# A change to a kernel

A Trainium2 kernel in raw Bass. Each change is traced through the code before it is run; then its result is given, and at the end why.

## The inputs

From the reference program:

~~~python
D_MODEL = 1024
BATCH = 1
SEQ = 128
DEPTH = 2
DEC_BATCH = 1
DEC_SEQ = 256
PAST_LEN = 128
GRID_W = 64
HEAD_DIM = 64
NA_HEADS = 4
NA_WIN_H = 8
NA_WIN_W = 16
MLA_HEADS = 6
MLA_Q_RANK = 256
MLA_KV_RANK = 128
MLA_NOPE_DIM = 64
MLA_ROPE_DIM = 32
MLA_V_DIM = 64
MLA_QK_DIM = MLA_NOPE_DIM + MLA_ROPE_DIM
SWA_HEADS = 6
SWA_KV_HEADS = 2
SWA_WINDOW = 128
ROPE_BASE = 10000.0
Q_BLOCK = 128
N_EXPERTS = 16
N_EXPERT_GROUPS = 4
EXPERTS_PER_GROUP = N_EXPERTS // N_EXPERT_GROUPS
TOP_K = 2
D_EXPERT = 512
RMS_EPS = 1e-6
N_MOD = 6
NA_IN = 3 * NA_HEADS * HEAD_DIM
MLA_IN = MLA_Q_RANK + MLA_KV_RANK + MLA_ROPE_DIM
SWA_IN = (SWA_HEADS + 2 * SWA_KV_HEADS) * HEAD_DIM
IN_WIDTH = NA_IN + MLA_IN + SWA_IN
MIX_WIDTH = NA_HEADS * HEAD_DIM + MLA_HEADS * MLA_V_DIM + SWA_HEADS * HEAD_DIM
kernel_name = "hybrid_prefix_flow_trunk_step"
~~~

The reference program's inputs, by name, type and shape:

~~~text
x_prompt: float32 [1, 128, 1024]
x_sample: float32 [1, 256, 1024]
c: float32 [1, 1024]
cache_na_k: float32 [1, 2, 128, 4, 64]
cache_na_v: float32 [1, 2, 128, 4, 64]
cache_mla_ckv: float32 [1, 2, 128, 128]
cache_mla_kpe: float32 [1, 2, 128, 32]
cache_swa_k: float32 [1, 2, 128, 2, 64]
cache_swa_v: float32 [1, 2, 128, 2, 64]
c_ctx: float32 [1024]
w_ada: float32 [2, 1024, 6144]
b_ada: float32 [2, 6144]
g_attn: float32 [2, 1024]
w_in: float32 [2, 1024, 1824]
g_mla_q: float32 [2, 256]
w_mla_qb: float32 [2, 256, 576]
g_mla_kv: float32 [2, 128]
w_mla_kvb: float32 [2, 128, 768]
na_rpb: float32 [2, 4, 15, 31]
swa_sink: float32 [2, 6]
w_out: float32 [2, 1024, 1024]
g_ffn: float32 [2, 1024]
w_router: float32 [1024, 16]
b_router: float32 [16]
w_gate: float32 [2, 16, 1024, 512]
w_up: float32 [2, 16, 1024, 512]
w_down: float32 [2, 16, 512, 1024]
g_final: float32 [1024]
~~~

## The kernel

This version passes the check below. Parts that the changes do not touch are left out, as marked.

~~~python
from contextlib import ExitStack
import numpy as np
import concourse.bass as bass
from concourse import mybir
F32 = mybir.dt.float32
F32R = mybir.dt.float32r
BF16 = mybir.dt.bfloat16
I32 = mybir.dt.int32
ALU = mybir.AluOpType
ACT = mybir.ActivationFunctionType
AX = mybir.AxisListType
P = 128
# ... lines 13 to 28 left out
NE, NG, EPG, TOPK = 16, 4, 4, 2
# ... lines 30 to 37 left out
BIG = 2048.0
TW = 2 * GW - 1
DRS = 2 * GR - 1
SLOTS = 6
CW = 4096
N_ADA, N_IN, N_OUT = 12, 4, 2
PASSES = NT
MOE_CH = 3 * NE
# ... lines 46 to 58 left out
LAYER_AT = [0, MOE_AT[0] + MOE_CH]
assert all((a + b) % SLOTS == 0 for a, b in zip(MOE_AT, LAYER_AT)) and LAYER_AT[1] % SLOTS == 0
# ... lines 61 to 70 left out
def constants():
# ... lines 72 to 111 left out
    put("before", np.tile((e[None, :] < e[:, None]).astype(np.float32).reshape(1, 16), (P, 1)))
    put("tokid", i[:, None] + P * np.arange(NT)[None, :] - BIG)
# ... lines 114 to 156 left out
        before = {busy[k] for k in taken if busy[k] is not None}
# ... lines 158 to 174 left out
PIECES = 2 * NT
def norm_no(l, which):
    return 2 * l + which
def squares_before(l, which):
    return (PIECES + KT) * l + PIECES * which
def roots_before(l, which):
    return 4 * l + 3 * which
def build(nc, A, C_dram, O):
    with ExitStack() as ctx:
        def sb(name, shape, dt=F32):
            return ctx.enter_context(nc.sbuf_tensor(name, shape, dt))
        def both(name, shape):
            with ExitStack() as first:
                plain = first.enter_context(nc.sbuf_tensor(name, shape, F32))
            return plain, sb(name + "_r", shape, F32R)
        def sem(name):
            return ctx.enter_context(nc.semaphore(name))
        ring, ring_r = zip(*(both(f"ring{i}", [P, CW]) for i in range(SLOTS)))
        cst = sb("cst", [P, KEPT_W])
        zT = sb("zT", [P, KT, T])
        hT = sb("hT", [P, KT, T])
        vT = sb("vT", [P, 2, P])
        modT = sb("modT", [P, DEPTH, 48, 2])
        gain = sb("gain", [P, 2, KT, 2])
        sil = sb("sil", [P, 3, 16])
        sil32 = sb("sil32", [P, KT, 32])
        arow = sb("arow", [P, 512])
        identb = sb("identb", [P, P], BF16)
        swab = sb("swab", [P, 2 * TS], BF16)
        sinks = sb("sinks", [P, DEPTH, SH])
        ns = sb("ns", [P, 6, NT])
        st = sb("st", [P, 4, 6, 2])
        nsink = sb("nsink", [P, DEPTH, 3, 2])
        wr = sb("wr", [P, KT, NE])
# ... lines 209 to 216 stand in the diff
        wkvb = sb("wkvb", [P, MH * (ND + VD)])
        WORK = 16384
        work, work_r = both("work", [P, WORK])
        at = [0]
        def carve(n, base=None, src=work):
            if base is not None:
                at[0] = base
            a = at[0]
            at[0] += n
            assert at[0] <= WORK, at[0]
            return src[:, a:a + n]
        def c3(v, a):
            return v.rearrange("p (a b) -> p a b", a=a)
        xrows = c3(carve(NT * D, 0), NT)
        vecs = c3(carve(2 * P), 2)
        swaf = carve(2 * TS)
        qna = c3(carve(2 * T, 0), 2)
        kna = c3(carve(2 * TK), 2)
        vna = c3(carve(4 * NAH * HD), 4)
        kpeT = carve(TK)
        mq = c3(carve(MH * T), MH)
        mk = c3(carve(MH * TK), MH)
        mv = c3(carve(4 * MH * VD), 4)
        swq = c3(carve(3 * T), 3)
        swk = carve(TK)
        swv = c3(carve(4 * SKV * HD), 4)
        bm_at = at[0]
        bm = c3(carve(2 * NAH * TS), 2 * NAH)
        pr_at = at[0]
        pr5 = c3(carve(5 * T), 5)
        pr = [pr5[:, 0], pr5[:, 1], pr5[:, 2], pr5[:, 3], pr5[:, 4], kpeT[:, 0:T]]
        sq_sum, sq_new = pr5[:, 0], [pr5[:, 1], pr5[:, 2]]
        pt = [c3(wqb[:].rearrange("p k n -> p (k n)")[:, 0:2 * T], 2), c3(wkvb[:, 0:2 * T], 2)]
        cnk = carve(NAH * HD, bm_at)
# ... lines 251 to 333 left out
        s_oneh = sem("s_oneh")
        s_slotp = sem("s_slotp")
        s_slot = sem("s_slot")
        s_gcol = sem("s_gcol")
        s_rest = sem("s_rest")
        s_g = [sem(f"s_g{i}") for i in range(2)]
        s_xt = sem("s_xt")
        s_xh = sem("s_xh")
        s_xs = sem("s_xs")
        s_hi = sem("s_hi")
        s_lo = sem("s_lo")
        s_hu = sem("s_hu")
        s_gd = sem("s_gd")
        s_gu = sem("s_gu")
        s_sg = sem("s_sg")
        s_a = sem("s_a")
        s_at = sem("s_at")
        s_ah = sem("s_ah")
        s_as = sem("s_as")
        s_y = sem("s_y")
        s_ys = sem("s_ys")
# ... lines 355 to 358 left out
        s_gf = {(l, p): [sem(f"s_g_{l}{p}{i}") for i in range(2)] for l in range(DEPTH) for p in range(1, PASSES)}
        s_scf = {(l, p): [sem(f"s_sc_{l}{p}{i}") for i in range(2)] for l in range(DEPTH) for p in range(1, PASSES)}
        s_further = sem("s_further")
        s_land = [sem(f"s_land{i}") for i in range(SLOTS)]
        s_land2 = [sem(f"s_landf{i}") for i in range(SLOTS)]
        s_fill = [sem(f"s_fill{b}") for b in range(NB)]
        s_evac = [sem(f"s_evac{b}") for b in range(NB)]
        def wait(eng, s, v):
            if isinstance(v, int) and v <= 0:
                return
            eng.wait_ge(s, v)
# ... lines 370 to 386 left out
            ins.then_inc(s_evac[JOB[j][0]], 1)
        def read_out(eng, j):
            eng.wait_ge(s_evac[JOB[j][0]], JOB[j][1] + 1)
        class Chain:
            def __init__(self, eng, s):
                self.eng, self.s, self.n = eng, s, 0
            def __call__(self, ins):
                self.n += 1
                ins.then_inc(self.s, 1)
                self.eng.wait_ge(self.s, self.n)
        def landed(l, k):
            slot, n = k % SLOTS, LAYER_AT[l] + k
            more = sum(parts - 1 for l2 in range(l + 1) for name, parts in PARTS.items()
                       for at_ in [STREAM[l2].index(name)] if at_ % SLOTS == slot and LAYER_AT[l2] + at_ <= n)
            return slot, 16 * (n // SLOTS + 1 + more)
        def arrived(eng, l, name):
            slot, v = landed(l, STREAM[l].index(name))
            eng.wait_ge(s_land[slot], v)
            return ring[slot][:]
        def sel(cond):
            return slice(TP, T) if cond == 0 else slice(0, TP)
        def further_passes(eng, most, run, skip, p=1):
            with eng.If(most > P * p):
                run(p)
                if p + 1 < PASSES:
                    further_passes(eng, most, run, skip, p + 1)
            with eng.Else():
                skip(p, PASSES - p)
        block = ctx.enter_context(nc.Block())
        def place(e_half, kind):
            pos = 3 * (1 + e_half) - 1 + kind
            return pos % SLOTS, pos // SLOTS
        def moe_land(l, p, slot, use):
# ... lines 420 to 426 stand in the diff
            if isinstance(e, int) and e in (0, NE):
                return first + (kind if e == 0 else MOE_CH - 1)
            return 3 * e - 1 + kind + first
        def gathers(l, p):
            return (s_g, [l * k for k in G_PASS]) if p == 0 else (s_gf[l, p], [0, 0])
        def scatters(l, p):
            return (s_sc, l * SC_PASS) if p == 0 else (s_scf[l, p], 0)
        def last_reader(l, k):
            kind, *x = STREAM[l][k]
            if kind == "ada":
                return (l, f"A{x[0]}{x[1]}")
            return (l, {"in": ("nak1", "nav2", "swv2", "swq2"), "out": ("op3", "op7")}[kind][x[0]])
        def ring_after_experts(sp, slot, n):
            s, back = ((s_gu, 1), (s_y, 2), (s_gd, 0), (s_gu, 0), (s_y, 1), (s_y, 0))[slot]
            sp.wait_ge(s, n * NE - back)
        wg_d = A["w_gate"].rearrange("l e (p k) n -> l e p (k n)", p=P)
        wu_d = A["w_up"].rearrange("l e (p k) n -> l e p (k n)", p=P)
        wd_d = A["w_down"].rearrange("l e (p k) n -> l e p (k n)", p=P)
        @block.sync
        def _(sp):
            sp.dma_start(cst[:], C_dram[:, 0:KEPT_W]).then_inc(s_const, 16)
            row = 0
            for name, n in (("b_ada", DEPTH * 48), ("g_attn", DEPTH * KT), ("g_ffn", DEPTH * KT)):
                sp.dma_start(vecs[row:row + n, 0, :], A[name].rearrange("l (j p) -> (l j) p", p=P)).then_inc(s_vec, 16)
                row += n
            sp.dma_start(vecs[0:8, 1, :], A["c"].rearrange("o (j p) -> (o j) p", p=P)).then_inc(s_vec, 16)
            sp.dma_start(vecs[8:16, 1, :], A["c_ctx"].rearrange("(j p) -> j p", p=P)).then_inc(s_vec, 16)
            sp.dma_start(vecs[16:24, 1, :], A["g_final"].rearrange("(j p) -> j p", p=P)).then_inc(s_vec, 16)
            sp.dma_start(vecs[24:28, 1, :], A["g_mla_q"].rearrange("l (j p) -> (l j) p", p=P)).then_inc(s_vec, 16)
            sp.dma_start(vecs[28:30, 1, :], A["g_mla_kv"]).then_inc(s_vec, 16)
            for t in range(NT):
                src = A["x_prompt"][0] if t == 0 else A["x_sample"][0, (t - 1) * P:t * P, :]
                sp.dma_start(xrows[:, t, :], src).then_inc(s_x[t], 16)
            def chunk(l, k, parts):
                slot = k % SLOTS
                if k >= SLOTS:
                    is_filled(sp, last_reader(l, k - SLOTS))
                elif l > 0:
                    if k == 4:
                        sp.wait_ge(s_yl[NT - 1], 16 * l)
                    ring_after_experts(sp, slot, PASSES * (l - 1) + 1)
# ... lines 468 to 500 left out
            for l in range(DEPTH):
# ... lines 502 to 512 left out
                def stream(p):
                    n = PASSES * l + p
                    def before(slot):
                        if p == 0:
                            is_filled(sp, last_reader(l, MOE_AT[l] - SLOTS + slot))
# ... lines 518 to 523 left out
                    def step(i, u):
                        e = 2 * i + 1 + u
                        for kind, (w, s, back) in enumerate(((wg_d, s_gd, 1), (wu_d, s_gu, 1), (wd_d, s_y, 2))):
                            slot, use = place(u, kind)
                            if isinstance(i, int) and i == 0 and use == 0:
                                before(slot)
                            elif isinstance(i, int) and i == 0:
                                sp.wait_ge((s_gd, s_gu)[slot], n * NE + 1)
                            else:
                                sp.wait_ge(s, e + n * NE - back)
                            load(l, p, slot, use, w, e - (kind == 2))
                    step(0, 0)
                    step(0, 1)
                    with sp.Fori(1, NE // 2 - 1) as i:
                        step(i, 0)
                        step(i, 1)
                    step(NE // 2 - 1, 0)
                    sp.wait_ge(s_gd, n * NE + NE - 1)
# ... lines 542 to 547 left out
                def skip_streams(p, many):
                    for s in s_land2:
                        wait(sp, s, 16 * (MOE_CH // SLOTS) * ((PASSES - 1) * l + p - 1))
                        for _ in range(many):
                            sp.sem_inc(s, 16 * MOE_CH // SLOTS)
# ... lines 553 to 562 left out
        def _(pe):
# ... lines 564 to 609 left out
            for l in range(DEPTH):
# ... lines 611 to 736 left out
                def values(i):
# ... lines 738 to 740 left out
                    if t == 0:
                        wait(pe, s_o, l * 8 + i // 3 - 1)
# ... lines 743 to 780 left out
                read_out(pe, (l, "router"))
                b = fill_begin((l, "routerT"))
                for t in range(NT):
                    last = turn_(b[:, t * P:(t + 1) * P], rlog[:, t * P:(t + 1) * P], ident)
                filled((l, "routerT"), last)
                for i in range(1, 2 * NT):
                    t, h = divmod(i, 2)
                    turn4((l, f"hr{t}{h}"), lambda k: hT[:, 4 * h + k, t * P:(t + 1) * P])
                for j in route[3:5]:
                    ada(j)
                pe.wait_ge(s_mask, l + 1)
                m = rw[:, 4, :].rearrange("p (t e) -> p t e", t=NT)
                b = fill_begin((l, "rank"))
                for t in range(NT):
                    for t2 in range(t):
                        mm(b[:, t * NE:(t + 1) * NE], ones, m[:, t2, :], start=(t2 == 0), stop=False)
                    last = mm(b[:, t * NE:(t + 1) * NE], cv("tri"), m[:, t, :], start=(t == 0), stop=True)
                filled((l, "rank"), last)
                for t in range(NT):
                    last = mm(banks[7][:, 0:NE], ones, m[:, t, :], start=(t == 0), stop=(t == NT - 1))
                last.then_inc(s_counted, 1)
                for j in route[5:]:
                    ada(j)
                for bk in range(NB):
                    pe.wait_ge(s_evac[bk], sum(JOB[j][0] == bk for j in LIST[:LIST.index((l, "y00") if l else (1, BETWEEN[0]))]))
                def experts(p):
                    n = PASSES * l + p
                    for q in range(NG):
                        pe.wait_ge(s_oneh, n * NG + q + 1)
                        for t in range(NT):
                            for e in range(EPG):
                                c = e * 4
                                last = mm(bS[q][:, c:c + 4], onehot[:, q % 2, t, e, :], vals[:, t, q * EPG + e, :],
                                          start=(t == 0 and e == 0), stop=(t == NT - 1), skip_group_check=True)
# ... lines 815 to 821 stand in the diff
                    def product(outs, x_hi, x_lo, slot, m, done):
                        nk = CW // 512 // len(outs)
                        hi, lo = (w.rearrange("p (k b n) -> p k b n", k=nk, n=512) for w in (w_hi[:, slot % 2, :], ring_r[slot][:]))
                        pe.wait_ge(s_hi, m + 1)
                        for half, b in enumerate(outs):
                            for k in range(nk):
                                mm(b[:], x_hi[:, k, :], hi[:, k, half, :], start=(k == 0), stop=False)
                                last = mm(b[:], x_lo[:, k, :], hi[:, k, half, :], start=False, stop=False)
                        last.then_inc(s_hu, 1)
                        pe.wait_ge(s_lo, m + 1)
                        for half, b in enumerate(outs):
                            for k in range(nk):
# ... lines 834 to 840 stand in the diff
                    def down(e, slot):
                        pe.wait_ge(s_as, n * NE + e + 1)
                        wait(pe, s_ys, n * NE + e)
                        product(bY, aT_hi, aT_lo, slot, chunk_no(l, p, e + 1, 2), s_y)
                    def turn_a(e):
                        pe.wait_ge(s_a, n * NE + e + 1)
                        for k in range(4):
                            last = turn_(bA[:, k * P:(k + 1) * P], sa[:, k::4], ident)
                        last.then_inc(s_at, 1)
                    g0, g1 = gathers(l, p)[1]
                    tokens(0, 0, g0 + 16)
                    pe.wait_ge(s_slot, NG * n + 3)
                    gate_up(0, (0, 1))
# ... lines 854 to 863 stand in the diff
                    step(0, 1)
# ... lines 865 to 883 stand in the diff
                        pe.wait_ge(s_ys, done * NE)
                    ada(j, 1)
                pe.wait_ge(s_ys, done * NE)
                for t in range(NT):
                    pe.wait_ge(s_ysum, l * NT + t + 1)
                    for h in range(2):
                        turn4((l, f"y{t}{h}"), lambda k: yl[:, t, 0, (4 * h + k) * P:(4 * h + k + 1) * P])
                    if t:
                        for h in range(2):
                            piece_sums(l + 1, t - 1, h)
                    for j in BETWEEN_ROWS if (l, t) == (0, 0) else []:
                        ada(j, 1)
                for h in range(2):
                    piece_sums(l + 1, NT - 1, h)
                for j in BETWEEN_SUMS if l == 0 else []:
                    ada(j, 1)
            spread("nfb", roots_before(DEPTH, 0) + 1)
            for h in range(2):
                if h == 0:
                    pe.wait_ge(s_hv, 4 * norm_no(DEPTH, 0) + 1)
                else:
                    read_out(pe, "nfb")
                for t in range(NT):
                    turn4(f"fo{t}{h}", lambda k: hT[:, 4 * h + k, t * P:(t + 1) * P])
        @block.scalar
        def _(act):
            A_ = nc.scalar.activation
            act.wait_ge(s_silx, 1)
            A_(sil[:, 1, :], sil[:, 0, :], ACT.Exp, scale=-1.0).then_inc(s_silx, 1)
            def copy(j, dst, n, rows=slice(0, P), scale=1.0):
                b = take(act, j)
                src = b[rows, 0:n]
                if len(dst.shape) == 3:
                    src = src.rearrange("p (a b) -> p a b", a=dst.shape[1])
# ... lines 918 to 947 left out
            for l in range(DEPTH):
# ... lines 949 to 1021 left out
                    if i >= 2:
                        act.wait_ge(s_pv, l * NS + i - 1)
                    take(act, (l, f"T{i}"))
                    evac((l, f"T{i}"), A_(pt[i % 2][:, :, 0:n], two_banks((l, f"T{i}"), n), ACT.Copy))
                act.wait_ge(s_qkv, l + 1)
                for i in range(NS + LAG_T):
                    for j in ada_in_step(i) if l == 0 else []:
                        ada_row(l, j)
                    if i >= LAG_T:
                        turned(i - LAG_T)
                    if i < NS:
                        exps(i)
                squares_behind_out(l)
                for j in route[0:3]:
                    ada_row(l, j)
                modulate(l, 1)
                copy((l, "router"), rlog, T)
                read_out(act, (l, "routerT"))
                A_(rw[:, 0, :], rw[:, 0, :], ACT.Exp, scale=-1.0).then_inc(s_rexp, 1)
                for t in range(NT):
                    copy((l, f"hr{t}0"), hrow[t][:, 0:512], 512)
                    copy((l, f"hr{t}1"), hrow[t][:, 512:1024], 512)
                    read_out(act, (l, f"hr{t}1"))
                    act.dma_start(hscr[t * P:(t + 1) * P, :], hrow[t]).then_inc(s_hscr, 16)
                for j in route[3:]:
                    ada_row(l, j)
                def experts(p):
                    n = PASSES * l + p
                    def upper(e, kind, slot, i=0, use=0):
                        m = chunk_no(l, p, e, kind)
                        s, v = moe_land(l, p, slot, use)
                        act.wait_ge(s, v + 16 * i)
                        if not (isinstance(e, int) and e == 0):
                            act.wait_ge(s_hu, m - 1)
# ... lines 1056 to 1062 stand in the diff
                    def silu(e):
                        act.wait_ge(s_gd, n * NE + e + 1)
                        wait(act, s_at, n * NE + e)
                        A_(sa, bG[:], ACT.Silu).then_inc(s_sg, 1)
                    def turned_upper(e):
                        act.wait_ge(s_at, n * NE + e + 1)
                        wait(act, s_y, n * NE + e)
                        A_(aT_hi, bA[:].rearrange("p (k s) -> p k s", k=4), ACT.Copy).then_inc(s_ah, 1)
                    def rows_out(e, par, stored):
                        act.wait_ge(s_y, n * NE + e + 1)
                        wait(act, scatters(l, p)[0][par], stored)
                        A_(ysb[:, par, 0:512], bY[0][:], ACT.Copy)
                        A_(ysb[:, par, 512:1024], bY[1][:], ACT.Copy).then_inc(s_ys, 1)
                    wait(act, s_y, n * NE)
                    upper(0, 0, 0)
                    upper(0, 1, 1)
                    tokens_upper(0)
                    upper(1, 0, place(0, 0)[0], 0, place(0, 0)[1])
                    silu(0)
                    tokens_upper(1)
                    upper(1, 1, place(0, 1)[0], 0, place(0, 1)[1])
                    turned_upper(0)
                    def step(i, u, last=False):
                        e = 2 * i + 1 + u
                        slot, use = place(u, 2)
                        upper(e, 2, slot, i, use)
                        silu(e)
# ... lines 1090 to 1099 stand in the diff
                    step(0, 1)
                    with act.Fori(1, NE // 2 - 1) as i:
# ... lines 1102 to 1115 stand in the diff
                act.wait_ge(s_sc[1], (l + 1) * SC_PASS)
                act.wait_ge(s_further, (PASSES - 1) * (l + 1))
                for t in range(NT):
                    act.dma_start(yl[:, t], yscr.rearrange("(k t p) d -> t p k d", k=TOPK, p=P)[t]).then_inc(s_yl[t], 16)
                for j in BETWEEN_LAST + BETWEEN_ROWS if l == 0 else []:
                    ada_row(1, j)
            piece_squares(lambda t, h: (DEPTH - 1, f"y{t}{h}"))
            for t in range(NT):
                copy(f"fo{t}0", xrows[:, t, 0:512], 512)
        @block.vector
        def _(v):
            tt, ts, stt, tc = (nc.vector.tensor_tensor, nc.vector.tensor_scalar, nc.vector.scalar_tensor_tensor,
                               nc.vector.tensor_copy)
            chain = Chain(v, s_chainv)
            v.wait_ge(s_const, 16)
            tc(identb[:], ident)
            v.wait_ge(s_swaf, 16)
            tc(swab[:], swaf)
            for name, i, n in (("vecA", 0, P), ("vecB", 1, 30)):
                b = take(v, name)
                evac(name, tc(vT[:, i, 0:n], b[:, 0:n]))
            read_out(v, "vecB")
            tc(sil[:, 0, :], vT[:, 1, 0:16]).then_inc(s_silx, 1)
            v.wait_ge(s_silx, 2)
            chain(ts(sil[:, 2, :], sil[:, 1, :], 1.0, None, ALU.add))
            chain(nc.vector.reciprocal(sil[:, 1, :], sil[:, 2, :]))
            nc.vector.memset(sil32[:, :, 2:32], 0.0)
            tt(sil32[:, :, 0:2].rearrange("p k c -> p c k"), sil[:, 0, :].rearrange("p (c k) -> p c k", c=2),
               sil[:, 1, :].rearrange("p (c k) -> p c k", c=2), ALU.mult).then_inc(s_sil, 1)
            for t in range(NT):
                b = take(v, f"x{t}0")
                evac(f"x{t}0", tc(zT[:, 0:4, t * P:(t + 1) * P], b[:].rearrange("p (a b) -> p a b", a=4)))
            read_out(v, "x20")
            read_out(v, "x21")
            def rsqrt(j, nfeat):
# ... lines 1151 to 1162 left out
                chain(ts(ns[:, 4, :].bitcast(I32), x.bitcast(I32), 1, None, ALU.logical_shift_right))
                ts(xh, x, -0.5, None, ALU.mult)
                chain(ts(y.bitcast(I32), ns[:, 4, :].bitcast(I32), -1.0, 1597463007.0, ALU.mult, ALU.add))
# ... lines 1166 to 1213 left out
            for l in range(DEPTH):
# ... lines 1215 to 1361 left out
                beaten(R[3], R[5], NT * NG)
                chain(ts(R[5], R[5], TOPK - 0.5, None, ALU.is_lt))
                chain(tt(R[6], R[3], R[5], ALU.mult))
                chain(nc.vector.tensor_reduce(R[7][:, 0:NT * NG], g4(R[6]), AX.X, ALU.add))
                beaten(R[7][:, 0:NT * NG], R[8][:, 0:NT * NG], NT)
                chain(ts(R[8][:, 0:NT * NG], R[8][:, 0:NT * NG], 0.5, None, ALU.is_lt))
                tt(g4(R[4]), g4(R[5]), R[8][:, 0:NT * NG].unsqueeze(2).to_broadcast([P, NT * NG, EPG]), ALU.mult)\
# ... lines 1369 to 1378 left out
                chain(tt(cmp1, spread4(R[4], "i"), before.unsqueeze(1).to_broadcast([P, NT * NG, EPG, EPG]), ALU.mult))
# ... lines 1380 to 1383 left out
                chain(tt(vals[:, :, :, 1], te(R[10]), tid, ALU.add))
                b = take(v, (l, "rank"))
                evac((l, "rank"), stt(rank, b[:, 0:NT * NE], 1.0, R[4], ALU.add, ALU.mult))
                for j in route[5:]:
                    ada(l, j)
                read_out(v, (l, "rank"))
                def experts(p):
                    n = PASSES * l + p
                    if p:
                        ts(rank, rank, -float(P), None, ALU.add).then_inc(s_rest, 1)
                        v.wait_ge(s_rest, (PASSES - 1) * l + p)
                        v.wait_ge(s_y, n * NE)
                        for k in range(2):
                            v.wait_ge(gathers(l, p - 1)[0][k], gathers(l, p - 1)[1][k] + G_PASS[k])
                            v.wait_ge(scatters(l, p - 1)[0][k], scatters(l, p - 1)[1] + SC_PASS)
                    rk = te(rank)
                    def slots(q):
                        v.wait_ge(s_slotp, NG * n + q + 1)
                        sl = bS[q][:, 0:4 * EPG].rearrange("p (e c) -> p e c", c=4)
                        c = slice(EPG * q, EPG * (q + 1))
                        ts(idxg[:, c], sl[:, :, 0], BIG, None, ALU.add)
                        ts(idxs[:, c], sl[:, :, 1], BIG, None, ALU.add)
                        nc.vector.tensor_reduce(gsl[:, c], sl[:, :, 2:4], AX.X, ALU.add).then_inc(s_slot, 1)
                    for q in range(NG):
                        if q >= 2:
                            slots(q - 2)
                        for t in range(NT):
                            ins = tt(onehot[:, q % 2, t], cv("iota").unsqueeze(1).to_broadcast([P, EPG, P]),
                                     rk[:, t, q * EPG:(q + 1) * EPG].unsqueeze(2).to_broadcast([P, EPG, P]), ALU.is_equal)
                        ins.then_inc(s_oneh, 1)
                    slots(NG - 2)
                    def rest(e, kind, slot):
                        m = chunk_no(l, p, e, kind)
# ... lines 1417 to 1423 stand in the diff
                        ins.then_inc(s_xs, 1)
                    def activate(e, par):
                        tc(gcol[:, par:par + 1], gsl[:, e:e + 1] if isinstance(e, int) else gsl[:, bass.ds(e, 1)]).then_inc(s_gcol, 1)
                        v.wait_ge(s_gcol, n * NE + e + 1)
                        v.wait_ge(s_gu, n * NE + e + 1)
                        v.wait_ge(s_sg, n * NE + e + 1)
                        stt(sa, bU[:], gcol[:, par:par + 1], sa, ALU.mult, ALU.mult).then_inc(s_a, 1)
                    def turned_rest(e):
                        v.wait_ge(s_ah, n * NE + e + 1)
                        tt(aT_lo, bA[:].rearrange("p (k s) -> p k s", k=4), aT_hi.bitcast(F32), ALU.subtract).then_inc(s_as, 1)
                    rest(0, 0, 0)
                    slots(NG - 1)
                    tokens_rest(0)
                    if p == 0:
                        v.wait_ge(s_counted, l + 1)
                        chain(nc.vector.tensor_reduce(cnt[:, 0:1], banks[7][:, 0:NE], AX.X, ALU.max))
                        tc(cnti[:, 0:1], cnt[:, 0:1]).then_inc(s_cnt, 1)
                    v.wait_ge(s_slot, NG * (n + 1))
                    rest(0, 1, 1)
                    activate(0, 0)
                    tokens_rest(1)
                    rest(1, 0, place(0, 0)[0])
                    turned_rest(0)
                    rest(1, 1, place(0, 1)[0])
                    def step(i, u, last=False):
# ... lines 1449 to 1457 stand in the diff
                    step(0, 0)
                    step(0, 1)
                    with v.Fori(1, NE // 2 - 1) as i:
# ... lines 1461 to 1473 stand in the diff
                def add_rows(t):
                    v.wait_ge(s_yl[t], 16 * (l + 1))
                    tt(yl[:, t, 0, :], yl[:, t, 0, :], yl[:, t, 1, :], ALU.add).then_inc(s_ysum, 1)
                for j in BETWEEN_LAST if l == 0 else []:
                    ada(1, j)
                add_rows(0)
                for t in range(NT):
                    cond = 1 if t == 0 else 0
                    for h in range(2):
                        if h and t + 1 < NT:
                            add_rows(t + 1)
                            for j in BETWEEN_ROWS if (l, t) == (0, 0) else []:
                                ada(1, j)
                        b = take(v, (l, f"y{t}{h}"))
                        for k in range(4):
                            x = zT[:, 4 * h + k, t * P:(t + 1) * P]
                            ins = stt(x, b[:, k * P:(k + 1) * P], modT[:, l, 40 + 4 * h + k, cond:cond + 1], x, ALU.mult, ALU.add)
                        evac((l, f"y{t}{h}"), ins)
                read_out(v, (l, "y21"))
            rsqrt((DEPTH, 0), D)
            normalise_last("nfb")
            for t in range(NT):
                b = take(v, f"fo{t}1")
                evac(f"fo{t}1", tc(xrows[:, t, 512:1024], b[:]))
        @block.gpsimd
        def _(g):
# ... lines 1500 to 1506 stand in the diff
            g.dma_start(brt[:], A["b_router"].rearrange("(o e) -> o e", o=1).to_broadcast([P, NE])).then_inc(s_bs, 16)
            g.dma_start(wr[:], A["w_router"].rearrange("(k p) e -> p k e", p=P)).then_inc(s_bs, 16)
            for i in range(DEPTH * NAH):
                g.dma_start(bpad[DRS * i:DRS * (i + 1), GW - NWW:GW + NWW - 1],
                            A["na_rpb"][i // NAH, i % NAH, NWH - GR:NWH + GR - 1, :]).then_inc(s_bp, 16)
            g.wait_ge(s_bp, 16 * DEPTH * NAH)
            nrow = DEPTH * NAH * DRS
            g.dma_start(bscr.rearrange("r (q c) -> r q c", q=GW), bpad[0:nrow, :].unsqueeze(1).to_broadcast([nrow, GW, TW]))\
                .then_inc(s_bscr, 16)
            for l in range(DEPTH):
                is_filled(g, "x21" if l == 0 else (l - 1, "y21"))
                if l == 0:
                    read_out(g, "vecB")
                chain(nc.gpsimd.memset(ckp[:, 0:ND], 0.0))
                for dst, src in ((cnk, A["cache_na_k"][0, l].rearrange("t h d -> t (h d)")), (cck, A["cache_mla_ckv"][0, l]),
                                 (csk, A["cache_swa_k"][0, l].rearrange("t h d -> t (h d)")), (ckp[:, ND:QKD], A["cache_mla_kpe"][0, l]),
                                 (vna[:, 3, :], A["cache_na_v"][0, l].rearrange("t h d -> t (h d)")),
                                 (swv[:, 3, :], A["cache_swa_v"][0, l].rearrange("t h d -> t (h d)"))):
                    g.dma_start(dst, src).then_inc(s_cache, 16)
                g.dma_start(wqb[:], A["w_mla_qb"][l].rearrange("(k p) n -> p k n", p=P)).then_inc(s_lat, 16)
                g.dma_start(wkvb[:], A["w_mla_kvb"][l]).then_inc(s_lat, 16)
                g.wait_ge(s_kr, l + 1)
                read_out(g, (l, "cache2"))
                nc.gpsimd.tensor_copy(mk[ND:QKD, :, :], kpeT[ND:QKD, :].unsqueeze(1).to_broadcast([RD, MH, TK])).then_inc(s_kpr, 1)
                read_out(g, (l, "rows2"))
                for name, src in (("new_na_k", rows_o[:, 0:2 * P]), ("new_mla_ckv", rows_o[:, 2 * P:3 * P]),
                                  ("new_swa_k", rows_o[:, 3 * P:4 * P]), ("new_mla_kpe", rows_o[:, 4 * P:4 * P + RD]),
                                  ("new_na_v", vna[:, 0, :]), ("new_swa_v", swv[:, 0, :])):
                    dst = O[name][0, l]
                    if len(dst.shape) == 3:
                        dst = dst.rearrange("t h d -> t (h d)")
                    g.dma_start(dst, src).then_inc(s_store, 16)
                g.wait_ge(s_bmd, 16 * GR * NAH * (l + 1))
                b3 = bm.rearrange("p h (r c) -> p (h r) c", c=GW)
                g.wait_ge(s_kpr, l + 1)
                nc.gpsimd.tensor_tensor(b3, b3, cv("colmask").unsqueeze(1).to_broadcast([P, 2 * NAH * GR, GW]), ALU.add)\
                    .then_inc(s_bm, 1)
                g.wait_ge(s_bs, 16 * 4)
                g.wait_ge(s_o, 8 * (l + 1))
                nc.gpsimd.memset(wr32[:, :, NE:32], 0.0).then_inc(s_wr, 1)
                nc.gpsimd.tensor_copy(wr32[:, :, 0:NE], wr[:]).then_inc(s_wr, 1)
                g.wait_ge(s_hscr, 16 * NT * (l + 1))
# ... lines 1549 to 1557 stand in the diff
                        if e < 2:
                            continue
                        g.wait_ge(s_ys, n * NE + e - 1)
                        g.indirect_dma_start(yscr, bass.IndirectOffsetOnAxis(ap=idxs[:, e - 2:e - 1], axis=0), ysb[:, e % 2, :], None,
                                             bounds_check=bound_y, oob_is_err=False).then_inc(scatters(l, p)[0][e % 2], 16)
                experts(0)
                g.wait_ge(s_cnt, l + 1)
                most = g.value_load(cnti[0:1, 0:1], min_val=0, max_val=T)
                def experts_and_scatters(p):
                    experts(p)
                    for k in range(2):
                        g.wait_ge(gathers(l, p)[0][k], G_PASS[k])
                        g.wait_ge(scatters(l, p)[0][k], SC_PASS)
                    g.sem_inc(s_further, 1)
                further_passes(g, most, experts_and_scatters, lambda p, many: g.sem_inc(s_further, many))
INS = ["x_prompt", "x_sample", "c", "cache_na_k", "cache_na_v", "cache_mla_ckv", "cache_mla_kpe", "cache_swa_k",
       "cache_swa_v", "c_ctx", "w_ada", "b_ada", "g_attn", "w_in", "g_mla_q", "w_mla_qb", "g_mla_kv", "w_mla_kvb", "na_rpb",
       "swa_sink", "w_out", "g_ffn", "w_router", "b_router", "w_gate", "w_up", "w_down", "g_final"]
OUTS = [("y_prompt", (1, TP, D)), ("y_sample", (1, TS, D)), ("new_na_k", (1, DEPTH, TP, NAH, HD)),
        ("new_na_v", (1, DEPTH, TP, NAH, HD)), ("new_mla_ckv", (1, DEPTH, TP, KR)), ("new_mla_kpe", (1, DEPTH, TP, RD)),
        ("new_swa_k", (1, DEPTH, TP, SKV, HD)), ("new_swa_v", (1, DEPTH, TP, SKV, HD))]
def kernel(**inputs):
    import numpy as _np
    import concourse.bacc as _bacc
    from concourse import mybir as _mybir
    from concourse.bass_utils import run_bass_kernel_spmd as _run
    nc = _bacc.Bacc("TRN2", target_bir_lowering=False, num_devices=1)
    arrays, args = {}, {}
    for name in INS:
        a = _np.ascontiguousarray(inputs[name])
        arrays[f"in_{name}"] = a
        args[name] = nc.dram_tensor(f"in_{name}", a.shape, _mybir.dt.from_np(a.dtype), kind="ExternalInput").ap()
    arrays["constants"] = constants()
    consts = nc.dram_tensor("constants", arrays["constants"].shape, F32, kind="ExternalInput").ap()
# ... lines 1592 to 1595 left out
~~~

## The check

Each version is built for the chip and then run in the instruction-level simulator with its race detector on. The run must end, and the outputs must be finite and agree with the reference within bounds. A version can fail by a data race, a semaphore race, a deadlock, NaN or inf, wrong values, a read of memory that it has not written, or a refusal by the build. The simulator fills memory that was never written with NaN and refuses most reads of bytes that still belong to an earlier tile.

## Change 1, to the kernel above

~~~diff
--- before.py
+++ after.py
@@ -209,8 +209,8 @@
         brt = sb("brt", [P, NE])
         cnt = sb("cnt", [P, 4])
         cnti = sb("cnti", [P, 2], I32)
-        idxg = sb("idxg", [P, NE + 1], I32)
-        idxs = sb("idxs", [P, NE + 1], I32)
+        idxg = sb("idxg", [P, NE], I32)
+        idxs = sb("idxs", [P, NE], I32)
         gsl = sb("gsl", [P, NE])
         gcol = sb("gcol", [P, 2])
         wqb = sb("wqb", [P, 2, MH * QKD])
@@ -420,7 +420,7 @@
             if p == 0:
                 return s_land[slot], landed(l, MOE_AT[l] + SLOTS * use + slot)[1]
             return s_land2[slot], 16 * ((MOE_CH // SLOTS) * ((PASSES - 1) * l + p - 1) + use + 1)
-        G_PASS = (16 * (NE // 2 + 1), 16 * (NE // 2))
+        G_PASS = (16 * (NE // 2), 16 * (NE // 2))
         SC_PASS = 16 * (NE // 2)
         def chunk_no(l, p, e, kind):
             first = MOE_CH * (PASSES * l + p)
@@ -815,7 +815,7 @@
                         last.then_inc(s_slotp, 1)
                     def tokens(e, par, land):
                         pe.wait_ge(gathers(l, p)[0][par], land)
-                        wait(pe, s_xs, n * (NE + 1) + e)
+                        wait(pe, s_xs, n * NE + e)
                         for k in range(KT):
                             last = turn_(bX[k // 4][:, (k % 4) * P:(k % 4 + 1) * P], grow[:, par, k::KT], ident)
                         last.then_inc(s_xt, 1)
@@ -834,7 +834,7 @@
                                 last = mm(b[:], x_hi[:, k, :], lo[:, k, half, :], start=False, stop=(k == nk - 1))
                         last.then_inc(done, 1)
                     def gate_up(e, slots):
-                        pe.wait_ge(s_xs, n * (NE + 1) + e + 1)
+                        pe.wait_ge(s_xs, n * NE + e + 1)
                         wait(pe, s_a, n * NE + e)
                         product([bG], xs_hi, xs_lo, slots[0], chunk_no(l, p, e, 0), s_gd)
                         product([bU], xs_hi, xs_lo, slots[1], chunk_no(l, p, e, 1), s_gu)
@@ -854,10 +854,11 @@
                     tokens(1, 1, g1 + 16)
                     pe.wait_ge(s_slot, NG * (n + 1))
                     turn_a(0)
-                    def step(i, u):
+                    def step(i, u, last=False):
                         e = 2 * i + 1 + u
                         gate_up(e, [place(u, kind)[0] for kind in range(2)])
-                        tokens(e + 1, u, (g0 if u == 0 else g1) + 16 * i + 32)
+                        if not last:
+                            tokens(e + 1, u, (g0 if u == 0 else g1) + 16 * i + 32)
                         down(e - 1, place(u, 2)[0])
                         turn_a(e)
                     step(0, 0)
@@ -865,19 +866,19 @@
                     with pe.Fori(1, NE // 2 - 1) as i:
                         step(i, 0)
                         step(i, 1)
-                    step(NE // 2 - 1, 0)
+                    step(NE // 2 - 1, 0, last=True)
                     down(NE - 1, SLOTS - 1)
                 experts(0)
                 pe.wait_ge(s_cnt, l + 1)
                 most = pe.value_load(cnti[0:1, 0:1], min_val=0, max_val=T)
                 def skip_experts(p, many):
                     pe.wait_ge(s_y, NE * (PASSES * l + p))
-                    for s, k in ((s_slotp, NG), (s_xt, NE + 1), (s_hu, MOE_CH), (s_gd, NE), (s_gu, NE), (s_at, NE),
+                    for s, k in ((s_slotp, NG), (s_xt, NE), (s_hu, MOE_CH), (s_gd, NE), (s_gu, NE), (s_at, NE),
                                  (s_y, NE)):
                         pe.sem_inc(s, many * k)
                 further_passes(pe, most, experts, skip_experts)
                 done = PASSES * (l + 1)
-                pe.wait_ge(s_xs, done * (NE + 1))
+                pe.wait_ge(s_xs, done * NE)
                 pe.wait_ge(s_as, done * NE)
                 for j in BETWEEN_LAST if l == 0 else []:
                     if JOB[1, j][0] == 5:
@@ -1056,7 +1057,7 @@
                             act.wait_ge(s_lo, m - 1)
                         A_(w_hi[:, slot % 2, :], ring[slot][:], ACT.Copy).then_inc(s_hi, 1)
                     def tokens_upper(e):
-                        act.wait_ge(s_xt, n * (NE + 1) + e + 1)
+                        act.wait_ge(s_xt, n * NE + e + 1)
                         wait(act, s_gu, n * NE + e)
                         A_(xs_hi[:, 0:4, :], bX[0][:].rearrange("p (k s) -> p k s", k=4), ACT.Copy)
                         A_(xs_hi[:, 4:8, :], bX[1][:].rearrange("p (k s) -> p k s", k=4), ACT.Copy).then_inc(s_xh, 1)
@@ -1090,10 +1091,11 @@
                         if not last:
                             slot, use = place(1 - u, 0)
                             upper(e + 1, 0, slot, i + u, use)
-                        tokens_upper(e + 1)
-                        if not last:
+                            tokens_upper(e + 1)
                             slot, use = place(1 - u, 1)
                             upper(e + 1, 1, slot, i + u, use)
+                        else:
+                            upper(NE, 2, SLOTS - 1, 0, NE // 2 - 1)
                         rows_out(e - 1, u, scatters(l, p)[1] + 16 * i)
                         turned_upper(e)
                     step(0, 0)
@@ -1102,14 +1104,13 @@
                         step(i, 0)
                         step(i, 1)
                     step(NE // 2 - 1, 0, last=True)
-                    upper(NE, 2, SLOTS - 1, 0, NE // 2 - 1)
                     rows_out(NE - 1, 1, scatters(l, p)[1] + SC_PASS - 16)
                 experts(0)
                 act.wait_ge(s_cnt, l + 1)
                 most = act.value_load(cnti[0:1, 0:1], min_val=0, max_val=T)
                 def skip_experts(p, many):
                     act.wait_ge(s_ys, NE * (PASSES * l + p))
-                    for s, k in ((s_xh, NE + 1), (s_hi, MOE_CH), (s_sg, NE), (s_ah, NE), (s_ys, NE)):
+                    for s, k in ((s_xh, NE), (s_hi, MOE_CH), (s_sg, NE), (s_ah, NE), (s_ys, NE)):
                         act.sem_inc(s, many * k)
                 further_passes(act, most, experts, skip_experts)
                 act.wait_ge(s_sc[0], (l + 1) * SC_PASS)
@@ -1417,7 +1418,7 @@
                         v.wait_ge(s_hi, m + 1)
                         tt(ring_r[slot][:], ring[slot][:], w_hi[:, slot % 2, :].bitcast(F32), ALU.subtract).then_inc(s_lo, 1)
                     def tokens_rest(e):
-                        v.wait_ge(s_xh, n * (NE + 1) + e + 1)
+                        v.wait_ge(s_xh, n * NE + e + 1)
                         for h in range(2):
                             ins = tt(xs_lo[:, 4 * h:4 * h + 4, :], bX[h][:].rearrange("p (k s) -> p k s", k=4),
                                      xs_hi[:, 4 * h:4 * h + 4, :].bitcast(F32), ALU.subtract)
@@ -1449,9 +1450,11 @@
                         e = 2 * i + 1 + u
                         rest(e, 2, place(u, 2)[0])
                         activate(e, 1 - u)
-                        tokens_rest(e + 1)
                         if not last:
+                            tokens_rest(e + 1)
                             rest(e + 1, 0, place(1 - u, 0)[0])
+                        else:
+                            rest(NE, 2, SLOTS - 1)
                         turned_rest(e)
                         if not last:
                             rest(e + 1, 1, place(1 - u, 1)[0])
@@ -1461,13 +1464,13 @@
                         step(i, 0)
                         step(i, 1)
                     step(NE // 2 - 1, 0, last=True)
-                    rest(NE, 2, SLOTS - 1)
                 experts(0)
                 v.wait_ge(s_cnt, l + 1)
                 most = v.value_load(cnti[0:1, 0:1], min_val=0, max_val=T)
                 def skip_experts(p, many):
                     v.wait_ge(s_lo, MOE_CH * (PASSES * l + p))
-                    for s, k in ((s_rest, 1), (s_oneh, NG), (s_slot, NG), (s_gcol, NE), (s_xs, NE + 1), (s_lo, MOE_CH),
+                    v.wait_ge(s_as, NE * (PASSES * l + p))
+                    for s, k in ((s_rest, 1), (s_oneh, NG), (s_slot, NG), (s_gcol, NE), (s_xs, NE), (s_lo, MOE_CH),
                                  (s_a, NE), (s_as, NE)):
                         v.sem_inc(s, many * k)
                 further_passes(v, most, experts, skip_experts)
@@ -1500,7 +1503,6 @@
             g.dma_start(swaf, C_dram[:, KEPT_W:CONST_W]).then_inc(s_swaf, 16)
             bound_h, bound_y = g.to_reg(T - 1), g.to_reg(TOPK * T - 1)
             chain = Chain(g, s_chainp)
-            nc.gpsimd.memset(idxg[:, NE:NE + 1], int(BIG))
             chain(nc.gpsimd.memset(bpad, 0.0))
             for l in range(DEPTH):
                 g.dma_start(sinks[:, l, :], A["swa_sink"][l:l + 1, :].to_broadcast([P, SH])).then_inc(s_bs, 16)
@@ -1549,9 +1551,9 @@
                 def experts(p):
                     n = PASSES * l + p
                     for e in range(-2, NE + 2):
-                        if e + 2 <= NE:
+                        if e + 2 < NE:
                             g.wait_ge(s_slot, NG * n + min((e + 2) // EPG, NG - 1) + 1)
-                            wait(g, s_xt, n * (NE + 1) + max(e + 1, 0))
+                            wait(g, s_xt, n * NE + max(e + 1, 0))
                             g.indirect_dma_start(grow[:, e % 2, :], None, hscr,
                                                  bass.IndirectOffsetOnAxis(ap=idxg[:, e + 2:e + 3], axis=0),
                                                  bounds_check=bound_h, oob_is_err=False).then_inc(gathers(l, p)[0][e % 2], 16)
~~~

### Trace

1. The hunks, in order.
- `idxg`, `idxs`: `[P, NE + 1]` becomes `[P, NE]`.
- `G_PASS`: (144, 128) becomes (128, 128), for `s_g` and `s_gf`.
- PE `tokens`, `gate_up`: the `s_xs` base is now `n * NE`.
- PE `step`: gains `last`, which drops `tokens(NE)`. This touches `bX`, `grow`, `s_xt`.
- PE skip and tail: `s_xt` step NE, `s_xs` wait `done * NE`.
- ACT `tokens_upper`: the `s_xt` base changes. The last step drops `tokens_upper(NE)` and moves `upper(NE, 2, 5, 0, 7)` ahead of `rows_out(14)` and `turned_upper(15)`. Skip `s_xh` is NE.
- DVE: the `s_xh` base changes. The last step drops `tokens_rest(NE)` and moves `rest(NE, 2, 5)` ahead of `turned_rest(15)`. The skip adds an `s_as` wait, and its `s_xs` step is NE.
- Pool: the memset of `idxg[:, NE]` is gone, the gather condition is `e + 2 < NE`, and the `s_xt` base changes.

2. Index bounds. Gathers read `idxg[:, e+2:e+3]` with e at most 13, so 15:16. Scatters read `idxs[:, e-2:e-1]` with e at most 17, so 15:16. `slots(q)` writes columns 4q to 4q+3, which covers 0 to 15. The removed memset wrote column 16 only, and it was not inside `chain(...)`, so no `s_chainp` count moves. Both tensors fit their uses.

3. Gather counts. Pool e from -2 to 13 gives 16 gathers, 8 on each parity: 128 and 128, equal to `G_PASS`. PE `tokens(0,0,g0+16)`, `tokens(1,1,g1+16)`. Step (0,0) asks for expert 2 at g0+32, the second even gather. Step (3,1) has e=8 and asks for expert 9 at g1+48+32=80, the fifth odd gather. Step (6,1) has e=14 and asks for expert 15 at 96+32=128, the eighth. Step (7,0) has `last=True` and asks for nothing. With g0 = `l * 128`, layer 1 starts at the true total. No wait asks for a 144 that never comes; DVE and Pool both read `G_PASS`.

4. Counts of `s_xt`, `s_xh`, `s_xs`. Each of `tokens`, `tokens_upper`, `tokens_rest` is called for 0, 1 and then e+1 for e=1..14: 16 calls. For pass n the base is 16n in every printed wait. Does any reuse wait lose its meaning? `tokens(e)` waits `s_xs >= 16n+e`, the previous read of `bX`. `tokens_upper(e)` waits `s_gu >= 16n+e`, the previous read of `xs_hi` and `xs_lo`. `gate_up(e)` waits `16n+e+1`. Pool's gather e+2 waits `s_xt >= 16n+e+1`, so `tokens(e)` has read that half of `grow`; at e=-2 and -1 it waits 16n, all of the previous pass. Each is exact.

5. Did the dropped dummy token step guard anything? `tokens_upper(16)` waited `s_gu` at 16(n+1). The next pass's `tokens_upper(0)` waits `s_gu` at its own 16n, the same value, so `xs_hi` stays protected. The next pass's `tokens(0)` waits `s_xs` at 16n, so `bX` does too. For `bS` banks, PE waits on `s_oneh`, and DVE first waits `s_y >= n * NE` plus gathers and scatters when p>0. `s_y` for expert 15 implies `s_as` 16 and `s_lo` 48, by the waits in `down` and `product`, and `s_xs` 16 by `gate_up(15)`. Covered.

6. Does moving chunk 47 on ACT close a cycle? `chunk_no` gives 44 and 45 for `gate_up(15)`, 46 for `down(14)`, 47 for `down(15)`. ACT in the last step runs: upper 46, `silu(15)`, upper 47, `rows_out(14)`, `turned_upper(15)`, `rows_out(15)`. Upper 47 waits:
- the landing in slot 5. SP loads after `sp.wait_ge(s_gd, n * NE + NE - 1)`, which is `gate(14)`, chunk 41, the former holder of slot 5. The load line itself is left out, but that printed wait needs nothing from ACT after this point.
- `s_hu >= 46`: the high part of chunk 45. PE needs `s_hi >= 46` and `s_lo >= 45` for it, both from the previous step, and `s_xs` 16 and `s_a` 15, also earlier.
- `s_lo >= 46`: `rest(15, 1)`, at the end of DVE's previous step.
None waits on `rows_out(14)` or `turned_upper(15)`.

7. DVE's last step: rest 46, `activate(15)`, rest 47, `turned_rest(15)`. `activate` waits `s_gu` 16 and `s_sg` 16; `silu(15)` precedes upper 47 on ACT, and `s_gu` needs only `s_lo` 46. Rest 47 waits `s_hi` 48, from upper 47, shown free in step 6. `turned_rest(15)` waits `s_ah` 16. That comes from `turned_upper(15)`, which waits `s_at` 16 and `s_y` 15. PE reaches `turn_a(15)` after `down(14)`, which needs `s_as` 15, `s_ys` 14, `s_hi` 47, `s_lo` 47: all produced before the moved calls. `rows_out(14)` also waits for its even store at 16*7=112; scatter 12 is the seventh, and needs `s_ys` 13. Then `down(15)` needs `s_as` 16, `s_ys` 15, `s_hi` 48, `s_lo` 48. There is no cycle.

8. Buffer overlap from the move. Upper 47 writes `w_hi[:, 1]`. Its last user is chunk 45 in slot 3: PE read it by `s_hu` 46, DVE by `s_lo` 46. Chunk 46 lives in `w_hi[:, 0]` and slot 4, which `down(14)` may still read; the halves are disjoint. Rest 47 rewrites slot 5, read by `gate(14)` long before, and its load has landed by upper 47's wait. `aT_hi` and `aT_lo` are rewritten only after `s_y` 15, directly for ACT and through `s_ah` for DVE. `bA` is overwritten by `turn_a(15)` after `s_as` 15. Closed by these waits.

9. Skip paths. The DVE's last counted instruction is now `turned_rest(15)`, not rest 47. Could the manual increment of `s_as` precede its completion increment? `v.wait_ge(s_as, NE * (PASSES * l + p))` was added for that. `s_lo` at 48n covers the earlier `s_xs`, `s_a` and `s_gcol` increments; the Trainium skill states VectorE's queue is strict FIFO. PE skip waits `s_y`, whose last increment follows the last `s_xt` and `s_at`; the skill states matmuls complete in program order. ACT waits `s_ys`, from `rows_out(15)`, still its last. Steps of 16 match step 4, so a skipped pass leaves the same totals as a run one.

10. Next layer. `ring_after_experts` uses `s_y` back 0 for slot 5 (chunk 47) and back 1 for slot 4 (chunk 46), both still true. PE's tail waits `s_xs`, `s_as`, `s_ys` at `done * NE`, so late DVE reads of `bX` and `bA` are over. No printed line treats `s_lo` alone as the end of DVE's expert work except the skip, repaired in step 9. The new parameter `last` in PE's `step` is not reassigned there; `tokens` and `product` own their own `last`.

11. Weighing. The dropped 17th token step carried no data, since its index was `BIG`. All printed counts move from 17 to 16 together. The riskiest new access is upper 47 writing `w_hi[:, 1]` before `turned_upper(15)`; it is closed by `s_hu >= 46` and `s_lo >= 46`, neither of which depends on later ACT work. Left-out lines could hold another use of the old count, but none is shown. The forecast is a pass.

Verdict before the run: it passes the check (chance of passing: 93 in 100).

### Result

The version passed the check. It also gave the right result on a Trainium2 chip.

## Why change 1 passed

A near version failed with a semaphore race:

~~~text
SemaphoreRace: PE (I-2527) waits for semaphore $163 s_as >= 16, which can be met by DVE (I-10099) (incremented it to 16) and also by DVE (I-10492) (incremented it to 48): on hardware the wait may pass after either.
~~~

From that version to this one:

~~~diff
--- before.py
+++ after.py
@@ -1470,4 +1470,5 @@
                 def skip_experts(p, many):
                     v.wait_ge(s_lo, MOE_CH * (PASSES * l + p))
+                    v.wait_ge(s_as, NE * (PASSES * l + p))
                     for s, k in ((s_rest, 1), (s_oneh, NG), (s_slot, NG), (s_gcol, NE), (s_xs, NE), (s_lo, MOE_CH),
                                  (s_a, NE), (s_as, NE)):
~~~

The change could most easily have broken in the DVE skip path. In the last step DVE now runs `rest(NE, 2, SLOTS - 1)` before `turned_rest(e)`. So `s_lo` can reach 48 while `turned_rest(15)`, which raises `s_as` to 16, is still outstanding. The near version then passed `v.wait_ge(s_lo, MOE_CH * (PASSES * l + p))` and ran `v.sem_inc(s, many * k)`. With p=1 and two passes skipped that adds 2·16=32, and 16+32=48, the message's second value.

The waiting instruction is likely `pe.wait_ge(s_as, n * NE + e + 1)` in `down(15)` with n=0. The two increments are likely `turned_rest(15)` and the skip. The added `v.wait_ge(s_as, NE * (PASSES * l + p))` makes the skip follow the 16th increment. Before the change `rest(NE, ...)` came after `turned_rest(15)` in DVE's order, so the `s_lo` wait sufficed.

The deciding rule, from the message, is that an increment which could otherwise meet a wait in place of one that the wait counted must be ordered after that wait or after the increments that it counted. The Trainium skill agrees that the sequencer waits only for dispatch of earlier engine instructions, so a sequencer increment can fire before they complete.

The other removals hold because the base, the skip step and the calls of `s_xt`, `s_xh` and `s_xs` all become 16, and `G_PASS` matches 8 gathers per parity.

The trace in hindsight. The forecast was right. Step 9 decided it: it asked whether the manual `s_as` increment could precede the completion increment and closed that with the added wait, exactly the near version's fault. Step 9 covers `s_a` by queue order, but the printed waits cover it too: `s_as` 16 needs `s_ah` 16, then `s_at` 16, then `s_a` 16. Step 11 ranks the early `w_hi[:, 1]` write as riskiest, while the near run shows the skip was the tighter place. Step 6 rested partly on the left-out SP load line, and step 11 left open other uses of the old count; the pass on simulator and chip gives no sign of trouble in either.

To carry over, when a reorder changes which instruction an engine issues last before a manual `sem_inc` on a skip path, check that, for each semaphore it raises that compute instructions of that engine increment, the skip waits for the last completion increment, either directly, through a chain of waits or by waiting for the increment of a later compute instruction of the same engine, or has an explicit drain of that engine before it, or is ordered after every wait that its increment could otherwise meet early.
